# A change to a kernel

A Trainium2 kernel in Tile. Each change is traced through the code before it is run; then its result is given, and at the end why.

## The reference

~~~python
import jax, jax.numpy as jnp
from jax import lax
import numpy as np
D_MODEL = 1024
BATCH = 1
SEQ = 1024
DEPTH = 2
N_MIXERS = 2
N_A_LAYERS = (DEPTH + 1) // 2
N_B_LAYERS = DEPTH // 2
HGRN_EXPAND = 128
HGRN_HEADS = D_MODEL // HGRN_EXPAND
HGRN_HEAD_K = HGRN_EXPAND
HGRN_HEAD_V = D_MODEL // HGRN_HEADS
HGRN_CHUNK = 32
CONV_WIDTH = 31
D_FF = 4 * D_MODEL
DEEPNORM_ALPHA = (2.0 * DEPTH) ** 0.25
DEEPNORM_BETA = (8.0 * DEPTH) ** -0.25
LN_EPS = 1e-5
RMS_EPS = 1e-6
GATE_EPS = 1e-6
kernel_name = "hgrn2_conformer_interleaved_deepnorm"
def layer_norm(x, g, b):
    x32 = x.astype(jnp.float32)
    mu = jnp.mean(x32, axis=-1, keepdims=True)
    var = jnp.mean(jnp.square(x32 - mu), axis=-1, keepdims=True)
    y = (x32 - mu) * lax.rsqrt(var + LN_EPS) * g.astype(jnp.float32) + b.astype(jnp.float32)
    return y.astype(x.dtype)
def chunkwise_gated_recurrence(q, k, v, b):
    C = q.shape[-2]
    causal = jnp.tril(jnp.ones((C, C), dtype=bool))[:, :, None]
    def step(S, inp):
        qc, kc, vc, bc = inp
        diff = bc[..., :, None, :] - bc[..., None, :, :]
        decay = jnp.where(causal, jnp.exp(jnp.where(causal, diff, 0.0)), 0.0)
        scores = jnp.einsum('bhtd,bhsd,bhtsd->bhts', qc, kc, decay)
        o = (jnp.einsum('bhts,bhsv->bhtv', scores, vc)
             + jnp.einsum('bhtd,bhdv->bhtv', qc * jnp.exp(bc), S))
        b_last = bc[..., -1:, :]
        S = (jnp.exp(b_last)[..., 0, :, None] * S
             + jnp.einsum('bhsd,bhsv->bhdv', kc * jnp.exp(b_last - bc), vc))
        return S, o
    S0 = jnp.zeros(q.shape[1:3] + (q.shape[-1], v.shape[-1]), jnp.float32)
    _, o = lax.scan(step, S0, (q, k, v, b))
    return o
def hgrn2_mixer(h, w_in, lb, norm_g, w_out):
    B_, S_, D = h.shape
    H, dk, dv, C = HGRN_HEADS, HGRN_HEAD_K, HGRN_HEAD_V, HGRN_CHUNK
    nC = S_ // C
    proj = h @ w_in
    q, fz, v, g = jnp.split(proj, 4, axis=-1)
    q = jax.nn.silu(q.astype(jnp.float32))
    lb32 = lb.astype(jnp.float32)
    f = lb32 + (1.0 - lb32) * jax.nn.sigmoid(fz.astype(jnp.float32))
    log_f = jnp.log(jnp.maximum(f, GATE_EPS))
    k = 1.0 - f
    def to_chunks(t, d):
        return t.astype(jnp.float32).reshape(B_, nC, C, H, d).transpose(1, 0, 3, 2, 4)
    qc, kc, vc = to_chunks(q, dk), to_chunks(k, dk), to_chunks(v, dv)
    bc = jnp.cumsum(to_chunks(log_f, dk), axis=-2)
    o = chunkwise_gated_recurrence(qc, kc, vc, bc)
    o = o.transpose(1, 0, 3, 2, 4).reshape(B_, S_, H, dv)
    o = o * lax.rsqrt(jnp.mean(jnp.square(o), axis=-1, keepdims=True) + RMS_EPS)
    o = o * norm_g.astype(jnp.float32).reshape(H, dv)
    o = o.reshape(B_, S_, D) * jax.nn.silu(g.astype(jnp.float32))
    return o.astype(h.dtype) @ w_out
def conformer_conv_mixer(h, w_pw1, b_pw1, w_dw, b_dw, ln_g, ln_b, w_pw2, b_pw2):
    u = h @ w_pw1 + b_pw1
    a, gate = jnp.split(u, 2, axis=-1)
    u = a * jax.nn.sigmoid(gate)
    u = lax.conv_general_dilated(
        u, w_dw[:, None, :].astype(u.dtype), window_strides=(1,), padding=[(CONV_WIDTH - 1, 0)],
        dimension_numbers=('NWC', 'WIO', 'NWC'), feature_group_count=D_MODEL) + b_dw
    u = jax.nn.silu(layer_norm(u, ln_g, ln_b))
    return u @ w_pw2 + b_pw2
def setup_inputs(seed: int = 0) -> dict:
    key = jax.random.key(seed)
    ks = jax.random.split(key, 20)
    D, F, K = D_MODEL, D_FF, CONV_WIDTH
    beta = DEEPNORM_BETA
    def nrm(k, shape, scale):
        return jax.random.normal(k, shape, jnp.float32) * scale
    x = nrm(ks[0], (BATCH, SEQ, D), 1.0)
    ln_mix_g = 1.0 + nrm(ks[1], (DEPTH, D), 0.02)
    ln_mix_b = nrm(ks[2], (DEPTH, D), 0.02)
    ln_ffn_g = 1.0 + nrm(ks[3], (DEPTH, D), 0.02)
    ln_ffn_b = nrm(ks[4], (DEPTH, D), 0.02)
    ffn_w1 = nrm(ks[5], (DEPTH, D, F), D ** -0.5 * beta)
    ffn_w2 = nrm(ks[6], (DEPTH, F, D), F ** -0.5 * beta)
    col_scale = jnp.concatenate([jnp.ones((2 * D,), jnp.float32), jnp.full((D,), beta, jnp.float32),
                                 jnp.ones((D,), jnp.float32)])
    a_w_in = nrm(ks[7], (N_A_LAYERS, D, 4 * D), D ** -0.5) * col_scale
    a_lb_logits = nrm(ks[8], (N_A_LAYERS, D), 0.5)
    a_norm_g = 1.0 + nrm(ks[9], (N_A_LAYERS, D), 0.02)
    a_w_out = nrm(ks[10], (N_A_LAYERS, D, D), D ** -0.5 * beta)
    b_w_pw1 = nrm(ks[11], (N_B_LAYERS, D, 2 * D), D ** -0.5)
    b_b_pw1 = nrm(ks[12], (N_B_LAYERS, 2 * D), 0.02)
    b_w_dw = nrm(ks[13], (N_B_LAYERS, K, D), K ** -0.5)
    b_b_dw = nrm(ks[14], (N_B_LAYERS, D), 0.02)
    b_ln_g = 1.0 + nrm(ks[15], (N_B_LAYERS, D), 0.02)
    b_ln_b = nrm(ks[16], (N_B_LAYERS, D), 0.02)
    b_w_pw2 = nrm(ks[17], (N_B_LAYERS, D, D), D ** -0.5 * beta)
    b_b_pw2 = nrm(ks[18], (N_B_LAYERS, D), 0.02)
    return {"x": x, "ln_mix_g": ln_mix_g, "ln_mix_b": ln_mix_b, "ln_ffn_g": ln_ffn_g, "ln_ffn_b": ln_ffn_b,
            "ffn_w1": ffn_w1, "ffn_w2": ffn_w2,
            "a_w_in": a_w_in, "a_lb_logits": a_lb_logits, "a_norm_g": a_norm_g, "a_w_out": a_w_out,
            "b_w_pw1": b_w_pw1, "b_b_pw1": b_b_pw1, "b_w_dw": b_w_dw, "b_b_dw": b_b_dw,
            "b_ln_g": b_ln_g, "b_ln_b": b_ln_b, "b_w_pw2": b_w_pw2, "b_b_pw2": b_b_pw2}
def reference(x, ln_mix_g, ln_mix_b, ln_ffn_g, ln_ffn_b, ffn_w1, ffn_w2,
              a_w_in, a_lb_logits, a_norm_g, a_w_out,
              b_w_pw1, b_b_pw1, b_w_dw, b_b_dw, b_ln_g, b_ln_b, b_w_pw2, b_b_pw2):
    lb_soft = jax.nn.softmax(a_lb_logits.astype(jnp.float32), axis=0)
    lb_all = jnp.cumsum(lb_soft, axis=0) - lb_soft[0]
    for i in range(DEPTH):
        j = i // N_MIXERS
        if i % N_MIXERS == 0:
            mix = hgrn2_mixer(x, a_w_in[j], lb_all[j], a_norm_g[j], a_w_out[j])
        else:
            mix = conformer_conv_mixer(x, b_w_pw1[j], b_b_pw1[j], b_w_dw[j], b_b_dw[j],
                                       b_ln_g[j], b_ln_b[j], b_w_pw2[j], b_b_pw2[j])
        x = layer_norm(DEEPNORM_ALPHA * x + mix, ln_mix_g[i], ln_mix_b[i])
        ff = jnp.square(jax.nn.relu(x @ ffn_w1[i])) @ ffn_w2[i]
        x = layer_norm(DEEPNORM_ALPHA * x + ff, ln_ffn_g[i], ln_ffn_b[i])
    return x
_drawn_inputs = setup_inputs
def setup_inputs(seed=0):
    import zlib
    import numpy as np
    out = dict(_drawn_inputs(seed))
    spreads = {}
    factors = {'a_norm_g': 8.0,
     'b_b_pw1': 8.0,
     'b_b_dw': 7.133,
     'b_ln_g': 8.0,
     'b_ln_b': 8.0,
     'b_b_pw2': 4.16}
    for name, (base, spread) in spreads.items():
        noise = np.random.default_rng([zlib.crc32(name.encode()), seed]).standard_normal(out[name].shape)
        drawn = base * np.exp(spread * noise) if base else spread * noise
        out[name] = __import__('jax').numpy.asarray(drawn.astype(out[name].dtype))
    for name, factor in factors.items():
        out[name] = (out[name] * factor).astype(out[name].dtype)
    return out
~~~

## The kernel

This version passes the check below. Parts that the changes do not touch are left out, as marked.

~~~python
from contextlib import ExitStack
from math import prod
import concourse.bass as bass
import concourse.tile as tile
from concourse import mybir
from concourse.masks import make_identity
F32 = mybir.dt.float32
F32R = mybir.dt.float32r
I32 = mybir.dt.int32
AF = mybir.ActivationFunctionType
ALU = mybir.AluOpType
PSUM = bass.MemoryType.PSUM
P = 128
# ... lines 14 to 17 left out
HT = 512
NTB = HT // P
# ... lines 20 to 26 left out
QSCALE = 2.0**-30
# ... lines 28 to 36 left out
        self.views, self.at = list(views), 0
# ... lines 38 to 40 left out
class Slots:
# ... lines 42 to 50 left out
    def load(self, pieces=1):
        src, slot = self.todo.pop(0), self.slots()
        self.queue.append(slot)
        if isinstance(src, tuple):
            for i in range(2):
                self.nc.sync.dma_start(out=slot[:, i].bitcast(F32), in_=src[i])
            yield
# ... lines 58 to 61 left out
        step = 1024 // pieces
        for i in range(pieces):
            c = slice(i * step, (i + 1) * step)
            self.nc.sync.dma_start(out=raw[:, c], in_=src[:, c])
            self.split(slot, raw, c)
            yield
# ... lines 68 to 81 left out
class Forms(Slots):
# ... lines 83 to 90 left out
    def add(self, x, y, out=None):
        out = self.sums() if out is None else out
        self.vector.tensor_tensor(out=out, in0=x, in1=y, op=ALU.add)
        return out
    def unit(self, aps, skip=0):
# ... lines 96 to 99 left out
        for x in a[skip:2]:
            self.form(x)
            yield
# ... lines 103 to 105 left out
        yield
        self.form(s1)
        yield
        s2 = self.add(s2, a[1], s2)
        self.form(self.add(a[0], a[2], a[2]))
        yield
        self.form(s2)
        yield
        self.form(a[3])
        yield
    def ahead(self, n):
        while self.todo and len(self.queue) < n:
# ... lines 118 to 120 left out
            if all([next(u, units) is None for u in units]):
# ... lines 122 to 133 left out
class Background:
# ... lines 135 to 137 left out
    def pump(self):
        now = self.pe[0] - self.margin
        while True:
            busy = False
            for jobs, clock in ((self.pooled, self.pool), (self.jobs, self.dve)):
                if jobs and clock[0] < now and not (self.hold and clock is self.pool):
                    busy |= self.step(jobs)
# ... lines 145 to 149 left out
    def step(jobs):
        at = next(jobs[0], jobs)
        if at is jobs:
            jobs.pop(0)
        return at is not WAIT
    def flush(self, job):
        for jobs in (self.pooled, self.jobs):
            while job in jobs:
                self.step(jobs)
# ... lines 159 to 172 left out
def body(ctx, tc, d, out):
    nc = tc.nc
    cst = ctx.enter_context(tc.tile_pool(name="cst", bufs=1))
# ... lines 176 to 181 left out
        at, top = int(kb * 1024), KBYTES * 1024
# ... lines 183 to 200 left out
    class Room:
        def __init__(self, parts, want):
            self.rings = {}
            parts = [list(p) for p in parts]
            for name, (shape, n, *dt) in sorted(want.items(), key=lambda w: -prod(w[1][0])):
                kb, at = (prod(shape) + 7) // 8 / 32, []
                for _ in range(n):
                    part = next(p for p in parts if p[1] - p[0] >= kb)
# ... lines 209 to 250 left out
    wide_t, rows = (HT,), (NTB, P)
# ... lines 252 to 256 left out
    def later(n, job):
        if n:
            waiting.append((ticks[0] + n, job))
        else:
            job()
    def tick(n=1):
        for _ in range(n):
            ticks[0] += 1
            for at, job in [w for w in waiting if w[0] <= ticks[0]]:
                waiting.remove((at, job))
                job()
    sums = {}
    def block_sums(name, layer, c, after=None, gap=0):
        t = sums[name, layer, c] = dram.tile([4, P, 1024], F32, name=f"sum_{name}{layer}{c}")
        v, w = t.rearrange("a p n -> p a n"), d[name][layer, c].rearrange("a p n -> p a n")
        queue = nc.sync if after is not None else nc.gpsimd
        if after is not None:
            nc.sync.dma_start(out=t[0:4:2, 0, 0:1], in_=after)
        queue.dma_start(out=v[:, 0:2], in_=w[:, 0:4:2])
        later(gap // 2, lambda: queue.dma_start(out=v[:, 2:4], in_=w[:, 0:2]))
# ... lines 277 to 279 left out
        for i, part in enumerate(parts):
            later((i + 1) * gap, part)
# ... lines 282 to 291 left out
        at = {1: (80, 88), 2: (96, 104), 5: (192, 200), 6: (208, 80), 7: (192, 200), 3: (208, 184), 4: (192, 200)}[i]
        VS[i] = [view(kb, (2, 1024), F32R, "vw") for kb in at]
    def outs_v(i):
        VO[i] = [view({1: 64, 6: 144, 5: 112, 4: 136}[i] + 2 * t, wide_t, F32, "vo") for t in range(NTB)]
# ... lines 296 to 312 left out
    def v_out(i, t):
# ... lines 314 to 318 left out
        if i == 4:
            nc.scalar.activation(o, ps, AF.Copy, scale=-1.0)
# ... lines 321 to 354 left out
    qs = cst.tile([P, 1], F32, name="qs")
    nc.gpsimd.memset(qs, QSCALE)
# ... lines 357 to 375 left out
    for t in range(NTB):
        v_out(1, t)
    cut_v(5, s5)
    def x6(*ks):
        minus(t6, x00, x11, ks)
        cut_x(6, t6, ks)
    def x7(*ks):
        diff(x01, x11, x01, ks)
        cut_x(7, x01, ks)
    v_products(2, [lambda: x6(0, 1), lambda: x6(2, 3), lambda: add_v(s5, s5, a0), lambda: cut_v(6, s5)])
    outs_v(5)
    lg = par[:, LB : LB + H]
    sm = cst.tile([P, 4, H], F32, name="sm")
    lb, oml, nrm = cst.tile([P, H], F32, name="lb"), cst.tile([P, H], F32, name="oml"), cst.tile([P, H], F32, name="nrm")
    def bounds():
        vector.tensor_tensor(out=sm[:, 0], in0=lg, in1=lg, op=ALU.subtract)
        nc.scalar.activation(sm[:, 1], sm[:, 0], AF.Exp)
        vector.reciprocal(sm[:, 2], sm[:, 1])
        vector.tensor_tensor(out=sm[:, 3], in0=sm[:, 1], in1=sm[:, 2], op=ALU.mult)
        vector.tensor_tensor(out=lb, in0=sm[:, 3], in1=sm[:, 3], op=ALU.subtract)
        vector.tensor_scalar(out=oml, in0=lb, scalar1=-1.0, scalar2=1.0, op0=ALU.mult, op1=ALU.add)
        vector.tensor_scalar(out=nrm, in0=par[:, NRM : NRM + H], scalar1=1.0 / QSCALE, scalar2=None, op0=ALU.mult)
    v_products(5, [lambda: x7(0, 1), lambda: x7(2, 3), lambda: add_v(a2, a2, a0), lambda: minus(x10, t6, x10, range(4))])
    cut_v(7, a2)
    outs_v(6)
    v_products(6, [lambda: cut_x(4, x10, (0, 1)), lambda: cut_x(4, x10, (2, 3)), lambda: add_v(a1, a1, s5), bounds])
    v_products(7, [lambda: cut_x(3, x11, (0, 1)), lambda: cut_x(3, x11, (2, 3)), lambda: cut_v(3, a1)])
    outs_v(4)
    od = [[dram.tile([P, HT], F32, name=f"od{h}{n}") for n in range(2)] for h in range(H)]
    zd = [dram.tile([P, H, HT], F32, name=f"zd{n}") for n in range(2)]
    fs = ring((152, 156, 128, 132), (2, HT), "fs", F32R)
    free = [view(kb, wide_t, F32, "pr") for kb in run(112, 5, 2)]
    total = view(122, wide_t, F32, "total")
    made, blocks_of, at_block, at_form = [], {}, [0], [0]
    def load_block():
        p, b = divmod(at_block[0], 4)
        if p < len(PAIRS) and free:
            at_block[0] += 1
            raw = blocks_of[p, b] = free.pop(0)
            nc.sync.dma_start(out=raw, in_=d["wp"][p, b])
    def make_form(wait=1):
        p, i = divmod(at_form[0], 7)
        if p == len(PAIRS):
            return
        at_form[0] += 1
        i, b, s = ORDER[i], [blocks_of.get((p, k)) for k in range(4)], fs()
        hi, lo = s[:, 0], s[:, 1]
        made.append(s)
        def plus(out, x, y):
            vector.tensor_tensor(out=out, in0=x, in1=y, op=ALU.add)
        raw = total if i == 6 else b[{1: 0, 2: 1, 5: 2, 7: 0, 3: 1, 4: 3}[i]]
        if i == 6:
            plus(total, b[0], b[3])
            plus(b[1], b[1], total)
        elif i == 5:
            plus(b[2], b[2], b[3])
        def low():
            vector.tensor_tensor(out=lo, in0=raw, in1=hi.bitcast(F32), op=ALU.subtract)
            if i == 2:
                plus(b[0], b[0], b[2])
            if i in (5, 7, 3, 4):
                free.append(raw)
                load_block()
        def high():
            nc.scalar.copy(out=hi, in_=raw)
            later(wait, low)
        later(wait if i in (6, 5) else 0, high)
    level_ps, out_ps = (banks[:, k : k + 2].rearrange("p k (a b) -> p (k a) b", b=P) for k in (3, 5))
    state_ps = banks[:, 7].rearrange("p (a b) -> p a b", b=P)
    qk, gates, vts = {}, {}, {}
    def mul(o, a, b):
        vector.tensor_tensor(out=o, in0=a, in1=b, op=ALU.mult)
    def cutout(t, at, dims):
        return bass.AP(tensor=t.tensor, offset=t.offset + at, ap=[t.ap[0], *dims])
    def load_values(i, at=None):
        h, half = divmod(i, 2)
        vts[i] = vs() if at is None else at
        nc.sync.dma_start(out=vts[i], in_=vd[h // 4][half][:, :, h % 4 * P : (h % 4 + 1) * P])
    def recurrence(h):
        B = qk[h]
# ... lines 456 to 464 stand in the diff
            t = totals[n].rearrange("p (b s) -> p s b", s=2)
# ... lines 466 to 473 stand in the diff
                tensor.matmul(level_ps[r : r + 32, c, 32 * i : 32 * i + 32], a[:, s : s + 32], b[:, s : s + 32], start=True, stop=True)
        def put(i):
            near = mask[:, i : i + 1, :].to_broadcast([P, 2 * NTB, 32]).bitcast(I32)
            vector.copy_predicated(blocks, near, level_ps[:, :, 32 * i : 32 * i + 32])
        def lay(r):
            nc.scalar.copy(out=A[r : r + 32, :, r : r + 32], in_=blocks[r : r + 32])
# ... lines 480 to 503 stand in the diff
        total(16)
        later(1, lambda: (scale(8), put(1)))
        yield
        levels(0, kd[:, 1], kd[:, 0])
        total(32)
        later(1, lambda: put(0))
        yield
        if h == H - 1:
            load_values(2 * h, F[:, :HT].rearrange("p (a b) -> p a b", a=NTB))
        levels(2, K, Q)
        total(64)
        later(1, lambda: (scale(16), put(2)))
        yield
        for n in (32, 64):
            for s in range(0, n2, 2 * n):
                c, r = divmod(s, P)
                tensor.matmul(level_ps[r : r + n, c, r + n : r + 2 * n], K[:, s : s + n], Q[:, s + n : s + 2 * n], start=True, stop=True)
            if n == 32:
                later(1, lambda: scale(32))
                later(2, lambda: [lay(r) for r in range(0, P, 32)])
                yield
        dec = p1("dec")
        later(1, lambda: (scale(64), vector.tensor_copy(out=dec, in_=totals[P])))
        later(2, lambda: [far(r) for r in range(0, P - 32, 32)])
        yield
        yield
        nk = 2 * NTB - 1
        for c in range(nk):
            tensor.transpose(out_ps[:, c, :], K[:, c * P : (c + 1) * P], ident)
        kt = p1("kt")
        later(1, lambda: nc.scalar.copy(out=kt[:, :nk], in_=out_ps[:, :nk]))
        if h == H - 1:
            load_values(2 * h + 1, F[:, HT:].rearrange("p (a b) -> p a b", a=NTB))
        yield
        o, on = F.rearrange("p (a b) -> p a b", b=P), kt.rearrange("p a b -> p (a b)")
        ready, states = set(), [None]
        def settle(half):
            ss = stat.tile([P, 2, 4], F32, tag="ss", name="ss")
            cs = range(half * NTB, half * NTB + NTB)
            for c in cs:
                nc.scalar.activation(o[:, c], out_ps[:, c, :], AF.Square, scale=1.0 / QSCALE, accum_out=ss[:, 0, c % NTB : c % NTB + 1])
            nc.gpsimd.tensor_scalar(out=ss[:, 1], in0=ss[:, 0], scalar1=1.0 / P, scalar2=RMS_EPS, op0=ALU.mult, op1=ALU.add)
            power_m_half(ss[:, 0], ss[:, 1], 4)
            def rest():
                for c in cs:
                    nc.scalar.activation(o[:, c], out_ps[:, c, :], AF.Copy, scale=ss[:, 0, c % NTB : c % NTB + 1])
                ready.add(half)
            later(3, rest)
        def give(half):
            while half not in ready:
                tick()
            part, cs = slice(half * HT, (half + 1) * HT), slice(half * NTB, half * NTB + NTB)
            for c in range(half * NTB, half * NTB + NTB):
                tensor.transpose(out_ps[:, c, :], o[:, c], ident)
            def end():
                nc.scalar.activation(on[:, part], out_ps[:, cs].rearrange("p a b -> p (a b)"), AF.Copy, scale=nrm[:, h : h + 1])
                if h == H - 1:
                    lastly[half] = on[:, part]
                    done[h, half] = ticks[0]
                else:
                    later(2, store)
            def store():
                nc.sync.dma_start(out=od[h][half], in_=on[:, part])
                done[h, half] = ticks[0]
            later(1, end)
        def values(c):
            return vts[2 * h + c // NTB][:, c % NTB]
        def outer(cs):
            for c in cs:
                tensor.matmul(state_ps[:, c % NTB], kt[:, c, :], values(c), start=True, stop=True)
        def chain(cs):
            for c in cs:
                new = p1("state")
                if c == 0:
                    vector.tensor_copy(out=new, in_=state_ps[:, 0])
                else:
                    vector.scalar_tensor_tensor(out=new, in0=states[c], scalar=dec[:, c : c + 1], in1=state_ps[:, c % NTB], op0=ALU.mult, op1=ALU.add)
                states.append(new)
        def attend(cs):
            for c in cs:
                tensor.matmul(out_ps[:, c, :], A[:, c, :], values(c), start=True, stop=c == 0)
                if c:
                    tensor.matmul(out_ps[:, c, :], Q[:, c * P : (c + 1) * P], states[c], start=False, stop=True)
        outer(range(NTB))
        later(1, lambda: chain(range(NTB)))
        yield
        attend(range(NTB))
        outer(range(NTB, nk))
        later(1, lambda: (chain(range(NTB, nk)), settle(0)))
        yield
        attend(range(NTB, 2 * NTB))
        later(1, lambda: settle(1))
        if h < H - 2:
            for half in range(2):
                load_values(2 * h + 2 + half)
        yield
        give(0)
        yield
        give(1)
    lastly, done, stored = {}, {}, {}
    recs, active, pace, alone = [], [], [0.0, 0.0], [False]
    LAG = 9
    def take():
        at = owners["at"] % 4
        owners["at"] += 1
        assert owners.get(at) not in gates, owners[at]
        owners[at] = None
        return p1("t"), at
    owners = {"at": 0}
    def silu(out, t, then):
        sg = p1("sq")
        nc.scalar.activation(sg, t, AF.Sigmoid)
        later(2, lambda: (mul(out, t, sg), then()))
    def evacuate(p, i, st, ps):
        kind, j = PAIRS[p]
        m, n = {2: (0, 0), 7: (1, 1), 3: (0, 1)}.get(i, (1, 0))
        def gate(t, at):
            def then():
                gates[2 * j + m, n] = t
                owners[at] = (2 * j + m, n)
            return then
        if i in (1, 6, 5):
            st[i] = take()
            nc.scalar.copy(out=st[i][0], in_=ps)
            return
        if kind == "q" and j not in qk:
            qk[j] = p1("qk")
        part = slice(n * HT, (n + 1) * HT)
        def gated_key(src, scale):
            K = qk[j][:, 1, part]
            nc.scalar.activation(K, src, AF.Sigmoid, scale=scale)
            nc.scalar.activation(K, K, AF.Identity, bias=lb[:, j : j + 1], scale=oml[:, j : j + 1])
        if i == 4:
            if kind == "q":
                gated_key(ps, -1.0)
                return
            t, at = take()
            sg = p1("sq")
            nc.scalar.activation(sg, ps, AF.Sigmoid, scale=-1.0)
            later(2, lambda: (vector.scalar_tensor_tensor(out=t, in0=ps, scalar=-1.0, in1=sg, op0=ALU.mult, op1=ALU.mult), gate(t, at)()))
            return
        t, at = st[{2: 1, 7: 5, 3: 6}[i]]
        if i == 7:
            vector.scalar_tensor_tensor(out=t, in0=t, scalar=-1.0, in1=ps, op0=ALU.mult, op1=ALU.subtract)
        else:
            vector.tensor_tensor(out=t, in0=t, in1=ps, op=ALU.add)
        if kind == "g":
            later(1, lambda: silu(t, t, gate(t, at)))
        elif m == 0:
            later(1, lambda: silu(qk[j][:, 0, part], t, lambda: None))
        else:
            later(1, lambda: gated_key(t, 1.0))
    turn_of = {"z": 0, "a": 1, "b": 2}
    def pair_product(p, i, f, st):
        ps = banks[:, st["banks"]["a" if i == 2 else "b" if i in (5, 3) else "z"]]
        for k in range(4):
            (lh, ll), (rh, rl) = two(f, slice(k * P, (k + 1) * P)), two(XF[i], k)
            group = {"skip_group_check": i not in (1, 2, 5)}
            tensor.matmul(ps, lh, rh, start=i in (1, 2, 5) and k == 0, stop=False, **group)
            tensor.matmul(ps, lh, rl, start=False, stop=False, **group)
            tensor.matmul(ps, ll, rh, start=False, stop=k == 3, **group)
            if k == 3:
                later(1 if p == len(PAIRS) - 1 and i in (3, 4) else 3, lambda: evacuate(p, i, st, ps))
            slot()
    def step():
        if recs and (not active or len(active) == 1 and active[0][2] >= LAG):
            active.append([recs[0], recurrence(recs.pop(0)), 0])
        if not active:
            return False
        if not (len(active) == 1 and active[0][0] == H - 1 and active[0][2] >= LAG):
            alone[0] = not alone[0]
            if alone[0]:
                return True
# ... lines 677 to 684 stand in the diff
        gate_turn()
        pace[0] += pace[1]
        if pace[0] >= 1:
            pace[0] = pace[0] - 1 if step() else 0.0
    to_load, loaded, to_gate = [], [], []
    def gate_turn():
        now = ticks[0]
        if to_load and len(loaded) < 2 and done.get(to_load[0], now) <= now - 7:
            at = to_load.pop(0)
            u = p1("u")
            nc.sync.dma_start(out=u, in_=od[at[0]][at[1]])
            loaded.append((at, u, now))
        if loaded and loaded[0][0] in gates and loaded[0][2] <= now - 9:
            (h, half), u, _ = loaded.pop(0)
            g = gates.pop((h, half))
            mul(g, u, g)
            def store():
                nc.sync.dma_start(out=zd[half][:, h, :], in_=g)
                stored[h, half] = ticks[0]
            later(2, store)
    oT, ws = [None, None], [[None] * 4, [None] * 4]
    def part_in(hi, lo, src):
        nc.scalar.copy(out=hi, in_=src)
        later(2, lambda: vector.tensor_tensor(out=lo, in0=src, in1=hi.bitcast(F32), op=ALU.subtract))
    staged = {}
    def fetch(n, kb):
        for i in range(4):
            staged[n, i] = view(kb + 4 * i, (1024,), F32, "raw")
            nc.sync.dma_start(out=staged[n, i], in_=d["wout"][n, i])
    def split_w(n, i, kb):
        ws[n][i] = view(kb, (2, 1024), F32R, "w")
        part_in(ws[n][i][:, 0], ws[n][i][:, 1], staged[n, i])
    def heads_in(half, a, b, kb):
        staged[half] = staged.get(half) or [view(kb + 4 * i, (2, HT), F32, "back") for i in range(3)]
        for h in range(a, b, 2):
            assert all(stored[k, half] <= ticks[0] - 4 for k in (h, h + 1))
            nc.sync.dma_start(out=staged[half][h // 2], in_=zd[half][:, h : h + 2, :])
    def split_heads(half, h):
        oT[half] = oT[half] or [half_x(32 * half, "oT")]
        o = oT[half][0]
        part_in(o[:, 0, h : h + 2], o[:, 1, h : h + 2], staged[half][h // 2])
    sixth = {}
    def bring(half):
        assert not loaded and not to_load and done[H - 2, half] <= ticks[0] - 4
        sixth[half] = p1("u")
        nc.sync.dma_start(out=sixth[half], in_=od[H - 2][half])
    def last_in(h, half, u):
        g = gates.pop((h, half))
        mul(u, u, g)
        later(1, lambda: part_in(oT[half][0][:, 0, h], oT[half][0][:, 1, h], u))
    def seam():
        plan = [
            (5, lambda: fetch(0, 0)), (15, lambda: split_w(0, 0, 136)), (17, lambda: split_w(0, 1, 144)), (19, lambda: split_w(0, 3, 120)),
            (21, lambda: split_w(0, 2, 152)), (13, lambda: heads_in(0, 0, 4, 32)), (19, lambda: heads_in(0, 4, 6, 32)),
            (24, lambda: split_heads(0, 0)), (26, lambda: split_heads(0, 2)), (29, lambda: split_heads(0, 4)),
            (16, lambda: bring(0)), (17, lambda: bring(1)), (27, lambda: last_in(H - 2, 0, sixth[0])), (36, lambda: last_in(H - 1, 0, lastly[0])),
            (21, lambda: heads_in(1, 0, 6, 64)), (38, lambda: split_heads(1, 0)), (41, lambda: split_heads(1, 2)), (44, lambda: split_heads(1, 4)),
            (25, lambda: fetch(1, 80)), (39, lambda: split_w(1, 0, 112)), (42, lambda: split_w(1, 1, 128)),
            (45, lambda: split_w(1, 2, 96)), (47, lambda: split_w(1, 3, 104)),
            (43, lambda: last_in(H - 2, 1, sixth[1])), (46, lambda: last_in(H - 1, 1, lastly[1])),
        ]
        for n, job in plan:
            later(n, job)
    for _ in range(5):
        load_block()
    v_products(3, [lambda: cut_v(4, a3), make_form, make_form])
    v_products(4, [make_form])
    fs.views.append(view(160, (2, HT), F32R, "fs"))
    two_t, chunks = (2 * HT,), (2 * NTB, P)
    p1 = Room(
        ((144, 152), (164, 172), (136, 144), (172, KBYTES)),
        {
            "qk": ((2, 2 * HT), 3), "kd": ((2, 2 * HT), 1), "at": (chunks, 1), "f": (two_t, 1), "T": (two_t, 1), "kt": (chunks, 1), "t": (wide_t, 4),
            "sq": (wide_t, 2), "u": (wide_t, 2), "mask": ((3, 32), 1), "blocks": ((2 * NTB, 32), 1), "rt": ((2 * P,), 1), "state": ((P,), 8), "dec": ((2 * NTB,), 2),
        },
    )
    vs = ring((124, 126), rows, "v")
    mask = p1("mask")
    A, blocks = p1("at"), p1("blocks")
    nc.sync.dma_start(out=mask, in_=d["mask"])
    nc.gpsimd.memset(A, 0.0)
    nc.gpsimd.memset(blocks, 0.0)
    for i in range(2):
        load_values(i)
    make_form()
    tick(4)
    for p, (kind, j) in enumerate(PAIRS):
        st = {"banks": dict(turn_of)}
        turn_of = {"z": turn_of["a"], "a": turn_of["b"], "b": turn_of["z"]}
        print('PAIR',p,ticks[0])
        pace[1] = 0.0 if p == 0 else 0.6 if p < 3 else 0.5
        if kind == "g" and p < len(PAIRS) - 1:
            to_load += [(2 * j, 0), (2 * j + 1, 1), (2 * j, 1), (2 * j + 1, 0)]
        if p == len(PAIRS) - 1:
            seam()
        for i in ORDER:
            if kind == "q" and i == 2:
                while any(a[0] <= j - 3 for a in active) or recs and recs[0] <= j - 3:
                    tick()
                    step()
            pair_product(p, i, made.pop(0), st)
            later(2, make_form)
            if (7 * p + ORDER.index(i)) % 6 == 1 and len(to_sum) > 4:
                block_sums(*to_sum.pop(0), gap=12)
        if kind == "q":
            later(4, lambda j=j: recs.append(j))
    early_out = ((0, 0), (1, 0), (2, 0))
    for k in range(KB):
        for (t, n), ps in zip(early_out, (banks[:, i] for i in range(3))):
            (lh, ll), (rh, rl) = wide(oT[0][0], t, ws[n])[k]
            tensor.matmul(ps, lh, rh, start=k == 0, stop=False)
            tensor.matmul(ps, lh, rl, start=False, stop=False)
            tensor.matmul(ps, ll, rh, start=False, stop=k == KB - 1)
            slot()
    while step():
        tick()
    tick(100)
    assert not waiting and not loaded and not to_load and not gates, (waiting, gates)
    order.close()
    oT = [o[0] for o in oT]
    def split(hi, lo, ps, scale=None):
        if scale is None:
            nc.scalar.copy(out=hi, in_=ps)
            vector.tensor_tensor(out=lo, in0=ps, in1=hi.bitcast(F32), op=ALU.subtract)
        else:
            nc.scalar.activation(hi, ps, AF.Copy, scale=scale)
            vector.scalar_tensor_tensor(out=lo, in0=ps, scalar=scale, in1=hi.bitcast(F32), op0=ALU.mult, op1=ALU.subtract)
    def vec(kb, name, layer):
        t = view(kb, (D,), F32, name)
        nc.sync.dma_start(out=t, in_=d[name][layer].partition_broadcast(P))
        return t
    def gain(kb, name, layer):
        return vec(kb, f"{name}_g", layer), vec(kb + 4, f"{name}_b", layer)
    def half_stats(bs, yt, j):
        vector.bn_stats(bs[:, j], yt[:, j * HT : (j + 1) * HT])
    def rstd_of(bs):
        mv = stat.tile([P, 5], F32, tag="mv", name="mv")
        vector.bn_aggr(mv[:, 0:2], bs)
        vector.tensor_scalar(out=mv[:, 2:3], in0=mv[:, 1:2], scalar1=LN_EPS, scalar2=None, op0=ALU.add)
        power_m_half(mv[:, 3:4], mv[:, 2:3], 1)
        return mv
    def moments(yt):
        bs = stat.tile([P, 2, 6], F32, tag="bs", name="bs")
        for j in range(2):
            half_stats(bs, yt, j)
        mv = rstd_of(bs)
        return mv[:, 0:1], mv[:, 3:4]
    def act_norm(yt, g, b, junk, behind=None):
        if behind is not None:
            nc.gpsimd.tensor_copy(out=junk[:, :1], in_=behind)
        m = stat.tile([P, 5], F32, tag="mv", name="mv")
        nc.scalar.activation(junk, yt, AF.Copy, accum_out=m[:, 0:1])
        vector.tensor_scalar(out=m[:, 1:2], in0=m[:, 0:1], scalar1=-1.0 / D, scalar2=None, op0=ALU.mult)
        nc.scalar.activation(junk, yt, AF.Square, bias=m[:, 1:2], accum_out=m[:, 2:3])
        vector.tensor_scalar(out=m[:, 3:4], in0=m[:, 2:3], scalar1=1.0 / D, scalar2=LN_EPS, op0=ALU.mult, op1=ALU.add)
        power_m_half(m[:, 4:5], m[:, 3:4], 1)
# ... lines 841 to 877 left out
    ts, t4s = ring(run(200, 2, 2), wide_t, "t"), ring(run(212, 4, 2), wide_t, "t4")
# ... lines 879 to 886 left out
    def x1_form(t, i, src=None, k=0):
        turn(tt[t][i] if src is None else src, xf[i], t, k, 4)
# ... lines 889 to 912 left out
    def store(layer, c, i, q, src):
        dst = hf[layer][c][i].rearrange("p (q h n) -> p q h n", q=2, h=2)
        nc.sync.dma_start(out=dst if q is None else dst[:, q], in_=src)
    class Up:
        def __init__(self):
            self.zs, self.ws = bank((0, 1, 2, 5)), bank((6, 7))
            self.c = ring(run(56, 4, 2), wide_t, "c")
# ... lines 920 to 922 left out
        def put(self, hr, m, n, t, src, scale):
            nc.scalar.activation(t, src, AF.Relu, scale=scale)
# ... lines 925 to 931 left out
        def form(self, c, i, f, copies=None, late=False):
            u = self.of.setdefault(c, {})
            for q in range(2):
# ... lines 935 to 946 left out
                else:
# ... lines 948 to 953 left out
                    m, n, scale = {7: (1, 1, -1.0), 3: (0, 1, 1.0)}[i]
                    self.put(u["h", q], m, n, t, t, scale)
# ... lines 956 to 988 left out
    def down_all(y, fw, fh, after, then=None, first=None):
# ... lines 990 to 992 left out
        def one(gi, i, f, h, start=False):
# ... lines 994 to 1006 left out
        for i in ORDER:
            for c in range(NFC if i != 4 else 2):
# ... lines 1009 to 1013 left out
                for gi in range(4):
                    one(gi, i, f, h, c == 0 and i in (1, 2, 5))
# ... lines 1016 to 1023 left out
        for gi in range(4):
            for c in range(0, NFC - 2, 2):
                one(gi, 4, f[c : c + 2], h[c : c + 2])
# ... lines 1027 to 1056 left out
    t7s = ring((48, 50), wide_t, "t7")
# ... lines 1058 to 1070 left out
    up.form(1, 1, early[1].take(1)[0], ring((208, 210), wide_t, "c1"))
# ... lines 1072 to 1076 left out
    for c in range(NFC):
# ... lines 1078 to 1085 left out
        if c == 0:
            up.settle(1)
            hold += [view(208, (2, 1024), F32, "spare"), view(216, (1024,), F32, "next")]
# ... lines 1089 to 1126 left out
    stA = {"hr": ring(run(0, 2, 8), (8, 256), "ha"), "r": ring(run(16, 2, 2), wide_t, "r")}
    big = Room(((144, 176), (216, 220)), {"u": ((PAD + HT,), 6), "r": (wide_t, 2), "cb": (wide_t, 4), "prod": (wide_t, 3), "z": (wide_t, 2), "halo": ((KB, PAD), 1)})
# ... lines 1129 to 1133 left out
    def pointwise(half, j):
# ... lines 1135 to 1142 left out
        nc.scalar.activation(sg, pg, AF.Sigmoid, bias=par[:, BPW1 + KB + j : BPW1 + KB + j + 1])
# ... lines 1144 to 1158 left out
    def convolve_pool(j, u, sums):
        while taken[0] - turned[0] == 4:
            yield WAIT
        taken[0] += 1
        sums["cb"] = cb = big("cb")
        if gate[0] is not None:
            nc.gpsimd.tensor_copy(out=cb[:, :1], in_=gate[0])
            gate[0] = None
        for k in range(TAPS - NPOOL, TAPS):
            first = k == TAPS - NPOOL
            tp = cb if first else big("prod")
            nc.scalar.activation(tp, u[:, k : k + HT], AF.Copy, scale=tap(j, k))
            if not first:
                pool.tensor_tensor(out=cb, in0=cb, in1=tp, op=ALU.add)
                yield
    def convolve(half, j, u, sums, other):
        while half > normed[0]:
            yield WAIT
# ... lines 1177 to 1179 left out
        nc.scalar.activation(ca, u[:, :HT], AF.Identity, bias=par[:, BDW + j : BDW + j + 1], scale=tap(j, 0))
        for i in range(1, TAPS - NPOOL):
# ... lines 1182 to 1185 left out
            yield
# ... lines 1187 to 1189 left out
        yield
# ... lines 1191 to 1202 left out
    def normalise(half):
# ... lines 1204 to 1218 left out
        for n in range(2):
            for t in range(NTB):
# ... lines 1221 to 1223 left out
                else:
                    nc.scalar.activation(cv, cv, AF.Identity, bias=mv[:, t, 4:5], scale=mv[:, t, 3:4])
    def finish(half):
        st = sT[half]
        def one(j):
# ... lines 1229 to 1234 left out
            nc.scalar.activation(sg, pt, AF.Sigmoid, bias=bj, scale=gj)
            nc.scalar.activation(z, pt, AF.Identity, bias=bj, scale=gj)
# ... lines 1237 to 1241 left out
        bg.chores += [lambda j=j: (one(j), one(j + 1)) for j in range(0, KB, 2)]
# ... lines 1243 to 1264 left out
    for op, i in steps:
        if op + str(i) in ("P10", "S0", "S1", "UA0", "UB0"):
            bg.done()
        bg.hold = op in ("N", "F", "S") or bg.hold and op == "P1"
# ... lines 1269 to 1271 left out
        bg.margin = 1e3 if op == "S" else 5.0 if op in ("N", "F") else 0.0 if op != "P1" else bg.margin
# ... lines 1273 to 1276 left out
        elif op == "F":
# ... lines 1278 to 1282 left out
        else:
            if i == 0:
                wa.raws = raws((184, 188))
                stB = {"hr": ring(run(0, 2, 16), (8, 2, 256), "hb"), "r": ring(run(128, 2, 2), wide_t, "r"), "t": ring(run(112, 4, 4), (2, 2, 256), "ht")}
# ... lines 1287 to 1311 left out
def _layout(inputs):
# ... lines 1313 to 1334 left out
    def chan(v):
        return v.reshape(-1, P).T
# ... lines 1337 to 1366 left out
~~~

## The check

Each version is built for the chip and then run in the instruction-level simulator with its race detector on. The run must end, and the outputs must be finite and agree with the reference within bounds. A version can fail by a data race, a semaphore race, a deadlock, NaN or inf, wrong values, a read of memory that it has not written, or a refusal by the build. The simulator fills memory that was never written with NaN and refuses most reads of bytes that still belong to an earlier tile. Tile gives a tile its slot at its first write; tiles of one tag take their slots in the order in which the code first writes them, while other ready work may be reordered; a deadlock over slots is found when the kernel is built.

## Change 1, to the kernel above

~~~diff
--- before.py
+++ after.py
@@ -456,9 +456,10 @@
         Q, K = B[:, 0], B[:, 1]
         n2 = 2 * HT
         F, T = p1("f"), p1("T")
-        totals = {1: F}
+        fours = F.rearrange("p (b s) -> p b s", s=4)
+        totals = {4: fours[:, :, 3]}
         at = 0
-        for n in (2, 4, 8, 16, 32, 64, 128):
+        for n in (8, 16, 32, 64, 128):
             totals[n] = T[:, at : at + n2 // n]
             at += n2 // n
         def total(n):
@@ -466,8 +467,8 @@
             mul(totals[2 * n], t[:, 0], t[:, 1])
         def scale(n):
             nb = n2 // (2 * n)
-            o = cutout(Q, n, [[n2 - n, 2], [2 * n, nb], [1, n]])
-            mul(o, o, cutout(totals[n], 0, [[1, 2], [2, nb], [0, n]]))
+            o, step = cutout(Q, n, [[n2 - n, 2], [2 * n, nb], [1, n]]), 4 if n == 4 else 1
+            mul(o, o, cutout(totals[n], 0, [[step, 2], [2 * step, nb], [0, n]]))
         def levels(i, a, b):
             for s in range(0, n2, 32):
                 c, r = divmod(s, P)
@@ -480,24 +481,25 @@
         def far(r):
             nc.scalar.copy(out=A[r : r + 32, :, r + 32 :], in_=level_ps[r : r + 32, :, r + 32 :])
         vector.tensor_scalar(out=F, in0=K, scalar1=GATE_EPS, scalar2=None, op0=ALU.max)
+        later(1, lambda: nc.scalar.activation(K, K, AF.Identity, bias=qs, scale=-QSCALE))
+        yield
+        pairs, kpairs, kfours = F.rearrange("p (b s) -> p b s", s=2), K.rearrange("p (b s) -> p b s", s=2), K.rearrange("p (b s) -> p b s", s=4)
+        mul(kpairs[:, :, 0], kpairs[:, :, 0], pairs[:, :, 1])
+        mul(pairs[:, :, 1], pairs[:, :, 1], pairs[:, :, 0])
+        yield
+        mul(kfours[:, :, :2], kfours[:, :, :2], fours[:, :, 3:].to_broadcast([P, 2 * P, 2]))
+        mul(fours[:, :, 2:], fours[:, :, 2:], fours[:, :, 1:2].to_broadcast([P, 2 * P, 2]))
         mul(Q, Q, F)
-        total(1)
-        later(1, lambda: nc.scalar.activation(K, K, AF.Identity, bias=qs, scale=-QSCALE))
-        yield
-        scale(1)
-        yield
-        total(2)
-        scale(2)
         yield
         rt, kd = p1("rt"), p1("kd")
         other, mine = [[n2 - 4, 2], [8, P], [1, 4]], [[n2 + 4, 2], [8, P], [1, 4]]
-        total(4)
         vector.reciprocal(rt, totals[4])
         nc.scalar.copy(out=cutout(kd, 4, other), in_=cutout(B, 4, other))
         yield
         mul(cutout(kd, 0, mine), cutout(B, 0, mine), cutout(rt, 0, [[1, 2], [2, P], [0, 4]]))
         scale(4)
         yield
+        total(4)
         total(8)
         yield
         levels(1, K, Q)
@@ -677,8 +679,10 @@
         for one in list(active):
             one[2] += 1
             print('STEP',one[0],one[2],ticks[0])
-            if next(one[1], one) is one:
-                active.remove(one)
+            def go(one=one):
+                if next(one[1], one) is one:
+                    active.remove(one)
+            later(1 if one is not active[0] and one[2] <= 6 else 0, go)
         return True
     def slot():
         tick()
~~~

### Trace

1. The diff, in order.
   - Hunk 1: `totals[1]` and `totals[2]` go. `totals[4]` becomes `fours[:, :, 3]`, a stride-4 view of `F` (tag "f"). `T` (tag "T") now holds only n = 8 to 128.
   - Hunk 2: `scale(4)` reads `totals[4]` with step 4.
   - Hunk 3: in-place prefix products in `F` replace `total(1)`, `scale(1)`, `total(2)` and `scale(2)`. `mul(Q, Q, F)` moves to advance 3, and `total(4)` moves from advance 4 to advance 6.
   - Hunk 4: the younger recurrence's first six advances run through `later(1, go)`.

2. Do the products agree with the old ones? Take block f0..f3.
   - Advance 2: K0 *= f1 and K2 *= f3, then F1 = f0f1 and F3 = f2f3. K is multiplied before F changes.
   - Advance 3: K0 and K1 *= F3 = f2f3. Then F2 = f0f1f2 and F3 = f0f1f2f3. Q is multiplied by F, giving Q0 f0, Q1 f0f1, Q2 f0f1f2, Q3 f0f1f2f3.
   - Old `scale(1)` gave Q1 *= f0 and K0 *= f1. Old `scale(2)` gave Q2,Q3 *= f0f1 and K0,K1 *= f2f3. The results match, so the algebra closes.

3. Shapes. n2 = 1024, so `fours` is [P, 256, 4] and the broadcast [P, 2 * P, 2] = [P, 256, 2] matches. Each in-place output overlaps its own in0 exactly, and in1 uses disjoint columns (3 against K, 1 against 2:4). All operands are fp32 SBUF on VectorE, which is legal. T needs 128+64+32+16+8 = 248 columns of its 1024.

4. `scale(4)`: Q starts at 4, and its second half starts at 4 + 1020 = 1024, which is K0. The factor view is based at F offset 3 with dims [4, 2], [8, 128], [0, 4], so it reads F3, F11, .. for Q and F7, F15, .. for K. The last index is 3 + 4 + 8*127 = 1023, in bounds. `rt` has 256 columns from `reciprocal(rt, totals[4])`, and its reader is unchanged. These close.

5. Does the delayed `go` break the order of K's activation against advance 2? With two recurrences active, `alone` makes every second `step()` call return early, so advances lie at least two ticks apart. `go` for advance 1 runs at T+1 and its K activation at T+2. Advance 2 is called at T+2 or later, and its `go` runs at T+3 or later. If the recurrence becomes `active[0]` meanwhile, `tick()` still runs the T+2 jobs before `step()`. `one=one` binds the loop variable, so this closes.

6. How long must `F` stay intact, and who else writes it? Before the change the last read of `F` was `scale(1)` in advance 2. Now `totals[4]` is read by `reciprocal` in advance 4, `scale(4)` in 5 and `total(4)` in 6. Tag "f" has count 1 in `p1` (`"f": (two_t, 1)`), so the older recurrence's `F` is the same memory. The older one reuses it as `o = F.rearrange(...)`, and `settle` writes `o[:, c]`.

7. Advances by count in one recurrence: 7 `levels(1..)`, 8 `levels(0..)`, 9 `levels(2..)`, 10 the n = 32 part, 11 n = 64 and `dec`, 12 empty, 13 transposes of K, 14 `outer(range(NTB))`, 15 `attend(range(NTB))` with `later(1, lambda: (chain(...), settle(0)))`, 16 `settle(1)`, 17 `give(0)`, 18 `give(1)`.

8. Alignment of two recurrences. A new one is appended once `active[0][2] >= LAG`, with LAG = 9. The loop then raises the older to 10 and the new one to 1. Old 15 therefore meets new 6. Does overlap happen? A pair has 28 slots. At pace 0.5 that is 14 `step()` calls and 7 real advances, while each recurrence needs 18 advances and Q/K pairs add one each. Overlap is normal operation.

9. The tick where old is at 15 and new at 6.
   - At tick T the loop visits the older one first. `later(0, go)` runs it at once, appending (T+1, chain and `settle(0)`) to `waiting`.
   - Next comes the new one. It is not `active[0]` and its count is 6, so `later(1, go)` appends (T+1, go).
   - `tick` walks `waiting` in list order. At T+1 `settle(0)` comes first: four Square activations write `o[:, 0]` to `o[:, 3]`, which is `F[:, 0:512]`. Then `go` runs `total(4)`, reading F3, F7, .., F511 of that range.

10. Could something restore the right order? Tile tracks dependencies in the traced order, so `total(4)` waits for the Square writes and then reads them. This is an orderly read of the wrong data, not a race. Without the delay `total(4)` would be traced at T, ahead of `settle(0)`. A larger lag moves the meeting to an earlier new advance (old 13 at the start gives new 3), where `F` is also still live. The lines building `Room` are partly left out, but a count of one gives no second place.

11. What does the wrong value do? `totals[8]` should hold products of gates at or below 1. For columns 0 to 63 it now holds products of squares of unnormalised outputs (`scale=1.0 / QSCALE` undoes the 2^-30). A gate near 0.5 with 128 channels gives a diagonal score near 13; v has spread near 0.5, so outputs are around 7 and squares around 50.
   - `totals[128]` multiplies 32 of them. With a mean log of about 2.7, that is near e^87, at the fp32 limit of about e^88.7, and many partitions pass it.
   - `scale(8)` to `scale(64)` put up to 30 such factors on both Q and K. Their product in the level matmuls far exceeds fp32 even with the 2^-30.
   - Infinities of both signs meet in a matmul sum, or infinity meets the zero from the RMS power, and NaN results. A milder size would leave finite wrong values.

12. Remaining places: `total(4)` before `total(8)` in advance 6 is the right order, and `scale(8)` in advance 7 finds `totals[8]` written. `take`, `kd` and `rt` keep their code order apart from the one-tick shift. No PSUM use moves within advances 1 to 6.

13. Forecast: the gate algebra holds, but the single "f" buffer is overwritten by the older recurrence's `settle(0)` before the delayed `total(4)` reads it, on every schedule with the minimum lag. Growth factors in place of decays should overflow and surface as NaN or inf first, with plain wrong values the next likeliest.

Verdict before the run: it produces NaN or inf (chance of passing: 10 in 100).

### Result

The version produced NaN or inf.

~~~text
NonfiniteError: ps_70 has 109 nonfinite elements, 0.4435221354166667%
~~~

## Trying a fix

Step 9 found it. In ps_70, 109 nonfinite elements at 0.4435221354166667% imply 24576 = 32 x 8 x 96, the shape far(0) reads: steps 10 and 11's overflow. The repair can separate F; a second buffer covers lags above 9 too, unlike exempting advance 6.

~~~diff
--- before.py
+++ after.py
@@ -759,5 +759,5 @@
         ((144, 152), (164, 172), (136, 144), (172, KBYTES)),
         {
-            "qk": ((2, 2 * HT), 3), "kd": ((2, 2 * HT), 1), "at": (chunks, 1), "f": (two_t, 1), "T": (two_t, 1), "kt": (chunks, 1), "t": (wide_t, 4),
+            "qk": ((2, 2 * HT), 3), "kd": ((2, 2 * HT), 1), "at": (chunks, 1), "f": (two_t, 2), "T": ((2 * P,), 1), "kt": (chunks, 1), "t": (wide_t, 4),
             "sq": (wide_t, 2), "u": (wide_t, 2), "mask": ((3, 32), 1), "blocks": ((2 * NTB, 32), 1), "rt": ((2 * P,), 1), "state": ((P,), 8), "dec": ((2 * NTB,), 2),
         },
~~~

Two recurrences alternate between two F buffers, so settle(0) cannot overwrite totals[4]; a buffer returns only after its owner has left active. T needs 248 columns, so 256 suffice and 3 KiB pay for most of the extra 4 KiB. By the printed sizes the last part would end near 219.44, while other views reach 220. Remaining risks are the left-out placement lines and a second fault hidden behind the NaN, but passing looks likely. Chance of passing: 83 in 100.

The patched version passed the check.

The run confirms that the version passes with a second "f" buffer; it was not run on a chip. The patch cures the fault: `settle(0)` of the older recurrence no longer writes the bytes that the younger `total(4)` reads. It gives up no overlap and no part of the change, only 1 KiB of space net. The cut of "T" was not tested alone, nor was any lag set on purpose.

## Why change 1 failed

With one place for `F`, the younger recurrence may use it only until the older one writes `o` there. In the passing kernel the last read of the gates in `F` was `scale(1)` in advance 2, when at a lag of 9 the older one stands at 11, four advances before the one that schedules `settle(0)`. The change carried reads on to advance 6, and its one-tick delay put that advance's `total(4)` behind `settle(0)`. The wrong value follows from the traced order, which Tile's semaphores keep, so a chip would compute with it too (not run).

The trace in hindsight. The forecast was right. Step 9 decided it, with steps 6 to 8 supplying the single place and the 15-to-6 meeting. Step 11 is false in "put up to 30 such factors on both Q and K. Their product in the level matmuls": `scale(64)` comes after the n = 64 matmuls, so these see at most 2 + 4 + 8 = 14 factors a side, 28 together. Its sizes (7, 50, mean log 2.7) were guesses. At that mean 28 factors give about e^76, or e^55 with the 2^-30, so "far exceeds fp32" does not follow either; only 109 of 24576 elements were nonfinite, which fits a tail of larger factors. Step 10 leaned on the partly unprinted `Room`; the patched version, which differs in two table entries, bears it out. The first result settles the doubt between overflow and finite wrong values.

To carry over. When a change makes a view of a one-place buffer live for more stages of a software pipeline, pair each later read or write with what the older instance does to that buffer at the stage it has then reached, including the list order of jobs due in the same tick.
